# A change to a kernel

A Trainium2 kernel in raw Bass. Each change is traced through the code before it is run; then its result is given, and at the end why.

## The inputs

From the reference program:

~~~python
D_MODEL = 1024
BATCH = 1
SEQ = 512
DEPTH = 2
MIX_WIDTH = D_MODEL
M_HEADS = 4
M_HEAD_DIM = (MIX_WIDTH // 2) // M_HEADS
M_WIDTH = M_HEADS * M_HEAD_DIM
A_HEADS = 8
A_HEAD_DIM = (MIX_WIDTH - M_WIDTH) // A_HEADS
A_WIDTH = A_HEADS * A_HEAD_DIM
D_FF = 4 * D_MODEL
CONV_WIDTH = 5
M_CHUNK = 64
DILATED_PATTERNS = ((128, 1), (512, 4), (2048, 16))
BAND_BLOCK = 64
ROPE_THETA = 10000.0
NORM_EPS = 1e-6
NEG_INF = -1e30
IN_SPLITS = (M_WIDTH, M_WIDTH, M_WIDTH, M_WIDTH, 2 * M_HEADS, 2 * M_HEADS, A_WIDTH, A_WIDTH, A_WIDTH)
IN_WIDTH = 4 * M_WIDTH + 4 * M_HEADS + 3 * A_WIDTH
DEPTH_2 = 1
CTX_LEN = 256
GRID_W = 64
N_MOD = 6
EPS = 1e-6
DA_HEADS = 8
DA_QK = 64
DA_V = 2 * DA_QK
DA_QK_COLS = DA_HEADS * 2 * DA_QK
DA_WIDTH = DA_HEADS * DA_V
ROPE_FREQS = DA_QK // 4
Q_BLOCK = 128
RW_HEADS = 16
RW_HEAD = 64
RW_WIDTH = RW_HEADS * RW_HEAD
RW_W_LORA = 64
RW_A_LORA = 64
RW_G_LORA = 128
RW_SHIFT_CH = 3 * RW_WIDTH + RW_W_LORA + RW_A_LORA + RW_G_LORA
L2_EPS = 1e-12
def setup_inputs(seed=0):
    out = dict(first_inputs(seed))
    for name, value in second_inputs(seed + 1).items():
        if name != "x":
            out[name + "_2"] = value
    return out
def setup_inputs(seed=0):
    import zlib
    import numpy as np
    out = dict(_drawn_inputs(seed))
    spreads = {}
    factors = {'gate_i_b': 8.0,
     'head_norm_g': 3.387,
     'b_mod_2': 3.077,
     'norm1_g_2': 3.926,
     'q_norm_g_2': 25.964,
     'k_norm_g_2': 25.741,
     'diff_out_g_2': 39.896,
     'rw_w_up_2': 5.708,
     'rw_a_up_2': 4.034,
     'rw_ln_g_2': 54.44,
     'rw_ln_b_2': 64.0,
     'norm2_g_2': 24.112,
     'diff_lambda_2': 3.581,
     'rw_a0_2': 2.791}
    for name, (base, spread) in spreads.items():
        noise = np.random.default_rng([zlib.crc32(name.encode()), seed]).standard_normal(out[name].shape)
        drawn = base * np.exp(spread * noise) if base else spread * noise
        out[name] = jnp.asarray(drawn.astype(out[name].dtype))
    for name, factor in factors.items():
        out[name] = (out[name] * factor).astype(out[name].dtype)
    return out
~~~

## The kernel

This version passes the check below. Parts that the changes do not touch are left out, as marked.

~~~python
from contextlib import ExitStack
import concourse.bass as bass
from concourse import mybir
F32 = mybir.dt.float32
F32R = mybir.dt.float32r
U32 = mybir.dt.uint32
I32 = mybir.dt.int32
ALU = mybir.AluOpType
ACT = mybir.ActivationFunctionType
AX = mybir.AxisListType
P = 128
D = 1024
DC = D // P
S = 512
ST = S // P
# ... lines 16 to 19 left out
M_HEADS, M_DIM = 4, 128
# ... lines 21 to 30 left out
        self.hi, self.lo = hi, lo
# ... lines 32 to 35 left out
        self.first, self.second, self.n = first, second, n
# ... lines 37 to 47 left out
    def __init__(self, pairs, after, wait=None):
        super().__init__(pairs)
        self.after, self.wait = after, wait
# ... lines 51 to 53 left out
        self.wait = wait
class Share:
    def __init__(self, arena):
        self.arena, self.at = arena, 0
# ... lines 58 to 93 left out
        nc.tensor.transpose(T["psum"][:, BANKS - 1, 0:P], T["ident"][:], T["ident"][:])
# ... lines 95 to 113 left out
        self.block = ExitStack()
        block = self.block.enter_context(self.nc.Block())
# ... lines 116 to 163 left out
        psum, ident = self.T["psum"], self.T["ident"]
# ... lines 165 to 178 left out
            self.nc.vector.scalar_tensor_tensor(self.hT.lo[:, c, :], self.T["psum"][:, c, :], self.gain(c),
                                                self.hT.hi[:, c, :].bitcast(F32), ALU.mult, ALU.subtract
                                                ).then_inc(self.operand_ready, 1)
# ... lines 182 to 231 left out
        before = self.sums_before(m) + which
# ... lines 233 to 253 left out
            nc.vector.tensor_scalar(whole[:, c, :], self.T["psum"][:, c, :], affine[:, 0, c:c + 1],
                                    affine[:, 1, c:c + 1], ALU.mult, ALU.add).then_inc(self.whole_ready, 1)
# ... lines 256 to 259 left out
def gemm_phase(nc, psum, blocks, tail=None, raw_ring=RAW_RING, side=None, early=None, once=False, idle=None):
# ... lines 261 to 422 left out
def hybrid_layer(nc, l, T):
    psum, ident, x = T["psum"], T["ident"], T["x"]
    cols, stats = T["cols"], T["stats"]
    I = T["in"]
# ... lines 427 to 433 left out
    with ExitStack() as ctx:
        def sb(name, shape, dt=F32):
            return mixing.enter_context(nc.sbuf_tensor(name, shape, dt))
# ... lines 437 to 463 left out
        def heads(acc):
# ... lines 465 to 492 left out
        gemm_phase(nc, psum, blocks, raw_ring=2, side=side, idle=(T, 34))
# ... lines 494 to 501 left out
    def out_groups(half, src, dst):
        def groups(w):
            return [(P, NB, [(src[:, c, t * P:(t + 1) * P], w[:, c, :]) for c in range(DC)],
                     lambda ch, acc, t=t: nc.vector.tensor_tensor(dst[:, t, half * NB:(half + 1) * NB], acc,
# ... lines 506 to 519 left out
        for half in range(2):
# ... lines 521 to 549 left out
        gemm_phase(nc, psum, blocks, tail=low_part, raw_ring=2, idle=(T, 26),
                   side=MlpSide(nc, T, x, xn, gain(8), hT, I["w_mod"][l], T["cond_d"].to_broadcast([P, 2, D]),
                                T["cols_d"][l]))
class MixerPreparation(NormLead):
# ... lines 554 to 589 left out
        for to, src in self.gains:
            nc.gpsimd.dma_start(to, src).then_inc(self.gains_loaded, 16)
        for to, src in self.params:
# ... lines 593 to 598 left out
        for to, src in self.tables:
# ... lines 600 to 676 left out
    def sums(self, dve, chain, d):
        nc, lse, G, E, M, gates = self.nc, self.lse, self.G, self.E, self.M, self.gates[0:4]
        ones = self.T["ones_row"]
# ... lines 680 to 696 left out
def mixer_phase(nc, T, side, qkpad, v_ext, mo, y, aqk, av, qp, rows, wt, slots, yT, weights):
    psum, ident, amask = T["psum"], T["ident"], T["amask"]
    maskF, maskB, maxima_d = T["maskF"], T["maskB"], T["maxima_d"]
    M_SCALE, A_SCALE = M_DIM ** -0.5, A_DIM ** -0.5
    UNITS = A_HEADS * ST
# ... lines 702 to 707 left out
    with ExitStack() as ctx:
        def sb(name, shape, dt=F32):
            return ctx.enter_context(nc.sbuf_tensor(name, shape, dt))
# ... lines 711 to 738 left out
        with Phase(nc, names) as (
# ... lines 740 to 851 left out
            def _(dve):
# ... lines 853 to 868 left out
                def weigh(v):
                    h, j, d, n = unit(v)
                    lo, hi = span(d, j)
# ... lines 872 to 918 left out
                def scale(u):
# ... lines 920 to 962 left out
            def _(act):
                chain = Chain(act, act_step)
                def memory_weights(v):
                    h, j, d, n = unit(v)
                    bias = gcol[:, 0, d, j, h:h + 1]
# ... lines 968 to 973 left out
                    lo, hi = ((j + 1) * P, S) if d == 0 else (0, j * P)
                    ins = nc.scalar.activation(we[:, v % 4, own], wt[:, n % 2, own], ACT.Exp, bias=bias)
                    if hi > lo:
                        ins = nc.scalar.activation(we[:, v % 4, lo:hi], rows[:, n % 4, lo:hi], ACT.Exp, bias=bias,
                                                   scale=-1.0)
# ... lines 979 to 983 left out
                def roots(first, last):
                    nc.scalar.activation(ss[:, 1, first * ST:last * ST], ss[:, 0, first * ST:last * ST], ACT.Sqrt,
                                         bias=eps[:], scale=1.0 / M_DIM).then_inc(m_root_taken, 1)
# ... lines 987 to 1033 left out
def constants():
# ... lines 1035 to 1044 left out
    qq, kk = np.arange(S)[:, None], np.arange(S)[None, :]
# ... lines 1046 to 1050 left out
CTX = 256
CT = CTX // P
N_ALL = CTX + S
AT = N_ALL // P
# ... lines 1055 to 1066 left out
def modulation_phase(nc, T, x, xn, sb):
    I, psum, affine, gate_rows, ident = T["in"], T["psum"], T["affine"], T["gate_rows"], T["ident"]
# ... lines 1069 to 1073 left out
    ones, st, st6 = sb("ones_all", [P, P]), sb("final_stats", [P, 4, ST]), sb("norm_stats", [P, 4, AT])
# ... lines 1075 to 1182 left out
class HeadNorm(Side):
# ... lines 1184 to 1191 left out
        self.nc, self.ident, self.sq = nc, T["ident"], sq
# ... lines 1193 to 1244 left out
    def scale(self, dve, chain, n):
# ... lines 1246 to 1263 left out
        for half in range(2):
# ... lines 1265 to 1272 left out
class ModulatedHeads(HeadNorm):
# ... lines 1274 to 1280 left out
        self.psum, self.affine, self.xn, self.whole, self.hT = T["psum"], T["affine"], xn, whole, hT
# ... lines 1282 to 1316 left out
    def quarter_vector(self, dve, chain, q):
        for c in range(QC * q, QC * q + QC):
            dve.wait_ge(self.transposed, c + 1)
            self.modulate(self.whole[:, c, CTX:], self.psum[:, c, :], 0, c).then_inc(self.whole_ready, 1)
# ... lines 1321 to 1336 left out
    def scalar(self, act, chain, b, g):
        HeadNorm.scalar(self, act, chain, b, g)
        if b == 0 and g in self.CTX_AT:
# ... lines 1340 to 1342 left out
            self.nc.scalar.copy(self.hT.hi[:, both, 0:CTX], self.whole[:, both, 0:CTX]).then_inc(self.ctx_high, 1)
# ... lines 1344 to 1375 left out
def diff_attention_phase(nc, T, qT, kT, v, neg, qp, oa, sq, gates_d, weights):
    psum, ident = T["psum"], T["ident"]
    SCALE = DA_QK ** -0.5
    UNITS = DA_HEADS * ST
    with ExitStack() as ctx:
        def sb(name, shape, dt=F32):
            return ctx.enter_context(nc.sbuf_tensor(name, shape, dt))
# ... lines 1383 to 1391 left out
        with Phase(nc, names) as (block, scores0_ready, scores1_ready, max0_taken, max1_taken, probs0_ready,
# ... lines 1393 to 1490 left out
            def _(act):
                def probs(m):
                    def step(u):
# ... lines 1494 to 1496 left out
                        nc.scalar.activation(pr[:, u % 4, m, :], S_of(m), ACT.Exp, bias=nm[:, m, u:u + 1],
                                             scale=SCALE, accum_out=ls[:, m, u:u + 1]).then_inc(probs_ready[m], 1)
                    return step
                def scale(u):
                    act.wait_ge(weights_ready, u + 1)
                    p1 = pr[:, u % 4, 1, :]
                    nc.scalar.activation(p1, p1, ACT.Copy, scale=ri[:, 2, u % 4:u % 4 + 1]).then_inc(scaled, 1)
# ... lines 1504 to 1513 left out
class MixerSpill(Side):
# ... lines 1515 to 1519 left out
        self.nc, self.R, self.zt, self.lo2, self.lora, self.gd = nc, R, zt, lo2, lora, gd
        self.loads = loads
        self.oa, self.sq, self.og, self.oaT_d, self.ident = heads
        self.tiles = [(b, self.OWN[g], R["zr_d"][4 * b + g], S) for b in range(2) for g in range(4)]
        for which, to in enumerate(("zk_d", "zv_d")):
# ... lines 1525 to 1532 left out
    def head_turns(self, h):
        rows = [(self.oa[:, i, h * P:(h + 1) * P], self.ident[:]) for i in range(ST)]
        def evac(ch, acc):
            return self.nc.scalar.activation(self.turned(h), acc.rearrange("p (i q) -> p i q", i=ST), ACT.Copy,
                                             scale=self.og[:])
        return (P, S, Turns(rows, lambda pe: pe.wait_ge(self.rows_scaled, h + 1)), evac, "a")
    def lead_vector(self, dve, chain):
        nc, sq, og = self.nc, self.sq, self.og
        nc.vector.tensor_scalar(sq[:, 1, :], sq[:, 0, :], 1.0 / P, EPS, ALU.mult, ALU.add).then_inc(self.mean_ready, 1)
        dve.wait_ge(self.root_taken, 1)
        nc.vector.reciprocal(sq[:, 0, :], sq[:, 2, :]).then_inc(self.inverse_ready, 1)
        nc.vector.tensor_scalar(og[:], og[:], 1.0 - LAM_INIT, None, ALU.mult).then_inc(self.inverse_ready, 1)
    def lead_scalar(self, act, chain):
        act.wait_ge(self.mean_ready, 1)
        self.nc.scalar.activation(self.sq[:, 2, :], self.sq[:, 1, :], ACT.Sqrt).then_inc(self.root_taken, 1)
# ... lines 1548 to 1552 left out
    def quarter_scalar(self, act, chain, q):
        if q == QUARTERS - 1:
            act.wait_ge(self.inverse_ready, 2)
# ... lines 1556 to 1563 left out
        nc, R = self.nc, self.R
        for dst, src in self.loads:
            nc.gpsimd.dma_start(dst, src).then_inc(self.constants_loaded, 16)
        for n, (b, g, to, width) in enumerate(self.tiles):
# ... lines 1568 to 1598 left out
def rwkv_phase(nc, T, R, lora, gd, ob_d, weights, chunks, last_stored):
    psum, ident, cst = T["psum"], T["ident"], R["cst"]
    I = T["in"]
    UNITS = 2 * DC
    EVEN, ODD = 0, 1
    LO, HI = (0, 512), (512, N_ALL)
    MERGE = 3
    orders = [list(range(NCH)), list(range(CCH - 1, -1, -1)) + list(range(NCH - 1, CCH - 1, -1))]
    zr, zk, zv = R["zr"], R["zk"], R["zv"]
    prm, up, gup = R["prm"], R["up"], R["gup"]
    kk, kr, nrm, dec, Lc, eR, aa = (R[n] for n in ("kk", "kr", "nrm", "dec", "Lc", "eR", "aa"))
    qr, wb, wk, vv = R["qr"], R["wb"], R["wk"], R["v"]
    X, U, AT, Y = R["X"], R["U"], R["AT"], R["Y"]
# ... lines 1612 to 1617 stand in the diff
    def flat(ap):
        return ap.rearrange("p c t -> p (c t)")
    def mask(ap):
        return ap.rearrange("p (c t) -> p c t", c=1).to_broadcast([P, 4, L_CH])
    def level(d, lv):
        return mask(cst["level"][:, d, lv, :].bitcast(U32))
    def strict(d):
        return mask(cst["strict"][:, d, :])
    def incl(d):
        return mask(cst["incl"][:, d, :])
# ... lines 1628 to 1630 left out
        for at in halves:
            last = nc.tensor.matmul(out[at], lhsT[at], rhs[at], start=start, stop=stop)
        return last
    def norm_bank(g, half):
        return (6, 5)[half] if g == 0 else 7
# ... lines 1636 to 1639 left out
    def stages(i):
        build = i if 0 <= i < UNITS else None
        scan = i - 1 if 0 <= i - 1 < UNITS else None
# ... lines 1643 to 1646 left out
        return build, scan, prep, norm, tile, final
    ITERATIONS = range(-1, UNITS + 2)
    SLOTS_ = 36
    TURNED_AT = {13: 0, 15: 1, 17: 2}
    scan_order = ((0, 1, 2), (0, 2, 1))
# ... lines 1652 to 1680 stand in the diff
                return cst["power"][:].to_broadcast([P, n])
            def presets(u):
                if u >= 3:
                    pool.wait_ge(n_ready, 12 * (u - 2))
# ... lines 1685 to 1696 stand in the diff
                build, scanned, prep, norm, tile, final = stages(i)
                if prep:
                    presets(prep)
                if final is not None:
                    inverse_deviations(final)
                if norm is not None:
                    inverse_norms(norm)
        @block.sync
        def _(sp):
            for g in range(DC + MERGE):
# ... lines 1707 to 1718 left out
                if g < DC:
                    if g >= 2:
                        sp.wait_ge(k_ready, 2 * (g - 1))
                        sp.wait_ge(r_ready, 2 * (g - 1))
# ... lines 1723 to 1730 stand in the diff
                    if g:
                        sp.wait_ge(v_turned, 3 * g)
                        sp.wait_ge(bonus_ready, g)
                    sp.dma_start(zv[:, L_CH:], R["zv_d"][g]).then_inc(v_loaded, 16)
                    sp.dma_start(zv[:, 0:L_CH], R["zv_d"][g, :, N_ALL - L_CH:]).then_inc(v_loaded, 16)
# ... lines 1736 to 1739 left out
        def _(pe):
# ... lines 1741 to 1806 left out
            def scan(k, u):
                n, step = divmod(k, 3)
                g, d = divmod(u, 2)
                c = orders[d][n]
                at = slice(c * L_CH, (c + 1) * L_CH)
                W, N, S_ = psum[:, 4, 0:L_CH], psum[:, 4, L_CH:2 * L_CH], psum[:, 5, 0:L_CH]
                v = vv[:, g % 2, c]
                if step == 0:
                    if n == 0:
                        pe.wait_ge(gram_k_read, 3 * u + 3)
                        pe.wait_ge(v_copied, 7 * (g + 1))
                        pe.wait_ge(y_final, 3 * u + 3)
                        if u:
                            pe.wait_ge(n_copied, 12 * u)
                    last = by_head(W, BT[:, u % 2, c], v, True, n == 0)
                    if n:
                        pe.wait_ge(s_copied, 11 * u + n)
                        last = by_head(W, qr[:, u % 3, 0, at], Ss[:, n % 2], False, True)
                    last.then_inc(w_ready, 1)
                elif step == 1:
                    pe.wait_ge(w_copied, 12 * u + n + 1)
                    by_head(N, Y[:, u % 3, c], Ww[:], True, True).then_inc(n_ready, 1)
                else:
                    if n < NCH - 1:
                        if n == 0:
                            pe.wait_ge(bt_copied, 3 * u + 3)
                            pe.wait_ge(kt_copied, 3 * u + 3)
                        by_head(S_, kt[:, u % 2, c], v, True, False)
                        if n:
                            by_head(S_, cst["eye"], Ss[:, n % 2], False, False)
                        pe.wait_ge(n_copied, 12 * u + n + 1)
                        by_head(S_, bt[:, u % 2, c], Nn[:], False, True).then_inc(s_ready, 1)
                    if n >= CCH:
                        x_ = c - CCH
                        first, last_ = d == 0 and n == CCH, d == 1 and n == NCH - 1
                        if first and g:
                            pe.wait_ge(y_taken, g)
                        y = psum[:, 6, x_ * L_CH:(x_ + 1) * L_CH]
                        by_head(y, vv[:, g % 2, c], Cc[:, u % 2, x_], first, False)
                        by_head(y, Ss[:, n % 2], qr[:, u % 3, 1, at], False, False)
                        pe.wait_ge(n_copied, 12 * u + n + 1)
                        by_head(y, Nn[:], Dd[:, u % 2, x_], False, last_).then_inc(y_done, 1)
            def lora_product(k, u):
                w, half = divmod(k // 2, 2)
                g, d = divmod(u, 2)
                lo, hi = (LO, HI)[half]
                if k == 0:
                    pe.wait_ge(up_loaded, 16 * (g + 1))
# ... lines 1855 to 1861 stand in the diff
                        pe.wait_ge(opened, 4 * u)
                else:
                    pe.wait_ge(opened, 4 * u + k // 2)
                nc.tensor.matmul(psum[:, 7, 0:hi - lo], up[:, w, d, :], lora[:, lo:hi], start=True, stop=True
                                 ).then_inc(lora_up, 1)
            def tile_product(k, g, u):
                if k == 9:
                    if u is not None:
                        pe.wait_ge(opened, 4 * u + 4)
                    pe.wait_ge(rk_ready, g + 1)
                    nc.tensor.matmul(psum[:, 7, :], cst["ones"][:], rk[:], start=True, stop=True
                                     ).then_inc(bonus_sums, 1)
                elif k in TURNED_AT:
                    b = TURNED_AT[k]
                    if b == 0:
                        pe.wait_ge(v_loaded, 32 * (g + 1))
                        pe.wait_ge(bonus_ready, g + 1)
                    else:
                        pe.wait_ge(v_copied, 7 * g + 1 + 2 * b)
                    for i in range(4):
# ... lines 1882 to 1899 stand in the diff
                    if u is not None:
                        pe.wait_ge(opened, 4 * u + 4)
                    elif g == DC - 1:
                        pe.wait_ge(ob_ready, g)
                    else:
                        pe.wait_ge(v_copied, 7 * DC)
                    nc.tensor.matmul(psum[:, 7, :], cst["ones"][:], yb[:], start=True, stop=True
                                     ).then_inc(mean_ready, 1)
# ... lines 1908 to 1933 stand in the diff
                        tile_product(k, tile, prep)
                    if norm is not None:
                        norm_product(k, norm)
                    if final is not None:
                        final_product(k, final, prep)
        @block.scalar
        def _(act):
# ... lines 1941 to 1954 left out
            def scan(k, u):
                n, step = divmod(k, 3)
                c = orders[u % 2][n]
                if step == 0:
                    act.wait_ge(w_ready, 12 * u + n + 1)
                    nc.scalar.copy(Ww[:], psum[:, 4, 0:L_CH]).then_inc(w_copied, 1)
                elif step == 1:
                    act.wait_ge(n_ready, 12 * u + n + 1)
                    if n > CCH:
                        act.wait_ge(y_done, 8 * u + n - CCH)
                    elif n == 0 and u:
                        act.wait_ge(y_done, 8 * u)
                    nc.scalar.copy(Nn[:], psum[:, 4, L_CH:2 * L_CH]).then_inc(n_copied, 1)
                elif n < NCH - 1:
                    if n == 0:
                        act.wait_ge(pl_ready, u + 1)
                    act.wait_ge(s_ready, 11 * u + n + 1)
                    nc.scalar.activation(Ss[:, (n + 1) % 2], psum[:, 5, 0:L_CH], ACT.Copy, scale=pl[:, u % 3, c:c + 1]
                                         ).then_inc(s_copied, 1)
            def open_lora(k, u):
                w, half = divmod(k // 2, 2)
                g, d = divmod(u, 2)
                lo, hi = (LO, HI)[half]
# ... lines 1978 to 1981 left out
                nc.scalar.activation((dec, aa)[w][:, lo:hi], psum[:, 7, 0:hi - lo], ACT.Tanh, scale=0.5,
                                     bias=prm[:, g, 10 + 2 * w + d:11 + 2 * w + d]).then_inc(opened, 1)
            def exps(k, u):
                if k == 7:
                    act.wait_ge(less_ready, u + 1)
                    nc.scalar.activation(dec[:], dec[:], ACT.Exp, scale=-DECAY).then_inc(exps_ready, 1)
                elif k == 8:
                    if u:
                        act.wait_ge(pl_ready, u)
                    nc.scalar.activation(eR[:], Lc[:], ACT.Exp, scale=-DECAY).then_inc(exps_ready, 1)
                else:
                    nc.scalar.activation(Lc[:], Lc[:], ACT.Exp, scale=DECAY).then_inc(exps_ready, 1)
            def tile_copies(k, g):
# ... lines 1995 to 1999 left out
                nc.scalar.copy(vv[64:P, g % 2, batch(b), :], turned[64:P, :, 1, :]).then_inc(v_copied, 1)
                if b:
                    nc.scalar.copy(vv[0:64, g % 2, 4 * b - 1:4 * b + 3, :], turned[0:64, :, 0, :]).then_inc(v_copied, 1)
                else:
                    nc.scalar.copy(vv[0:64, g % 2, 0:3, :], turned[0:64, 1:4, 0, :]).then_inc(v_copied, 1)
                    nc.scalar.copy(vv[0:64, g % 2, NCH - 1, :], turned[0:64, 0, 0, :]).then_inc(v_copied, 1)
            def norm_steps(k, g):
                if k == 17:
                    act.wait_ge(kr_ready, g + 1)
                    if g:
# ... lines 2010 to 2020 stand in the diff
                    if g:
                        act.wait_ge(ob_ready, g)
# ... lines 2023 to 2035 stand in the diff
                exps(k, 0)
# ... lines 2037 to 2048 stand in the diff
                        exps(k, prep)
                    if tile is not None and k in TURNED_AT:
                        tile_copies(k, tile)
                    if norm is not None:
                        norm_steps(k, norm)
                    if final is not None:
                        final_steps(k, final)
        @block.vector
        def _(dve):
# ... lines 2058 to 2104 left out
            def prepare(k, u):
# ... lines 2106 to 2111 left out
                elif k == 3:
                    dve.wait_ge(shares_ready, u + 1)
                    nc.vector.tensor_tensor_scan(run(Lc[:]), cst["reset"][:], run(dec[:]), 0.0, ALU.mult, ALU.add
                                                 ).then_inc(sums_ready, 1)
                elif k == 4:
                    dve.wait_ge(sums_ready, u + 1)
# ... lines 2118 to 2130 stand in the diff
                    dve.wait_ge(exps_ready, 3 * u + 1)
                    if u >= 3:
                        dve.wait_ge(w_ready, 12 * (u - 2))
                    nc.vector.tensor_tensor(qr[:, u % 3, 0], kk[:], dec[:], ALU.mult).then_inc(q_ready, 1)
                elif k == 13:
# ... lines 2136 to 2138 left out
                    nc.vector.tensor_tensor(qr[:, u % 3, 1, CTX:N_ALL], zr[:, g % 2], eR[:, CTX:], ALU.mult).then_inc(r_ready, 1)
                elif k == 15:
# ... lines 2141 to 2144 left out
                    nc.vector.scalar_tensor_tensor(wb[:], cells(nrm[:]), -0.5, cells(Lc[:]), ALU.mult, ALU.mult).then_inc(wb_ready, 1)
                elif k == 23:
# ... lines 2147 to 2150 left out
                elif k == 22:
                    if u >= 3:
                        dve.wait_ge(s_copied, 11 * (u - 2))
                    nc.vector.tensor_copy(pl[:, u % 3, :], cells(eR[:])[:, :, (L_CH - 1) * (1 - d)]
# ... lines 2155 to 2161 stand in the diff
                    dve.wait_ge(bonus_sums, g + 1)
                    dve.wait_ge(v_loaded, 32 * (g + 1))
                    nc.vector.tensor_tensor(bonus[:, g % 2, :], psum[:, 7, :], zv[:, L_CH + CTX:], ALU.mult
# ... lines 2165 to 2175 stand in the diff
                    nc.vector.scalar_tensor_tensor(yb[:], psum[:, 7, :], -1.0 / 64, yb[:], ALU.mult, ALU.add
                                                   ).then_inc(centred, 1)
# ... lines 2178 to 2194 stand in the diff
                        dve.wait_ge(ob_stored[g % 2], 16 * (g // 2))
                    nc.vector.tensor_tensor(ob_tile(g), yb[:], psum[:, 7, :], ALU.mult).then_inc(ob_ready, 1)
# ... lines 2197 to 2203 stand in the diff
                    if build is not None:
                        solve(k, build)
                    if build is not None:
# ... lines 2207 to 2209 left out
                    if tile is not None and k in (6, 11):
                        bonuses(k, tile)
                    if prep is not None and (prep or k > 4):
# ... lines 2213 to 2226 left out
        self.first, self.stored = first, stored
# ... lines 2228 to 2270 left out
        first = {0: 0, 4: DC, 6: 2 * DC, 8: 3 * DC}
# ... lines 2272 to 2287 left out
def rwkv_constants():
# ... lines 2289 to 2305 left out
    out["eye"] = (row == col).astype(f)
    tt = np.arange(N_ALL)
    out["reset"] = np.broadcast_to((tt % L_CH != 0).astype(f), (P, N_ALL)).copy()
# ... lines 2309 to 2314 stand in the diff
    f = np.float32
    inv = (f(10000.0) ** (-np.arange(16, dtype=f) / f(16))).astype(f)
    tok = np.arange(S)
    C = np.ones((N_ALL, 2, 2, 16), f)
    Sn = np.zeros((N_ALL, 2, 2, 16), f)
    for a, pos in enumerate((tok // 64, tok % 64)):
        ang = pos.astype(f)[:, None] * inv
        C[CTX:, a, :, :] = np.cos(ang)[:, None, :]
        Sn[CTX:, a, 0, :] = -np.sin(ang)
        Sn[CTX:, a, 1, :] = np.sin(ang)
# ... lines 2325 to 2328 left out
        def sb(name, shape, dt=F32):
            return ctx.enter_context(nc.sbuf_tensor(name, shape, dt))
# ... lines 2331 to 2340 left out
        self.nc, self.psum, self.qT, self.sel, self.gate = nc, T["psum"], qT, sel, gate
# ... lines 2342 to 2351 left out
        self.hi = sb("pos_hi", [P, 2, TOPK], U32)
# ... lines 2353 to 2378 left out
        first = self.top[:, 0, :].rearrange("p (a o) -> p a o", o=1).to_broadcast([P, TOPK, TOPK])
# ... lines 2380 to 2384 left out
        nc, hi, hif, pick, found = self.nc, self.hi, self.hif, self.pick, self.found
# ... lines 2386 to 2411 left out
def expert_phase(nc, T, x, h, hT, search, sel, gate, out, sb):
    I, psum, ident, stats = T["in"], T["psum"], T["ident"], T["stats"]
# ... lines 2414 to 2433 left out
    with Phase(nc, [f"row_landed{i}" for i in range(RB)] + [f"wq_landed{i}" for i in range(WR)] +
# ... lines 2435 to 2495 left out
        def _(dve):
# ... lines 2497 to 2500 left out
            def inverse(a, b):
                nc.vector.reciprocal(stats[:, 2, a:b], stats[:, 1, a:b]).then_inc(inverse_ready, 1)
            def first_tile():
# ... lines 2504 to 2509 left out
                dve.wait_ge(inverse_ready, 1)
# ... lines 2511 to 2516 left out
                dve.wait_ge(squared, ST - 1)
# ... lines 2518 to 2585 left out
        def _(act):
            def whole(t, c):
                nc.scalar.activation(hT[:, c, own(t)], chunk(t, c), ACT.Identity, bias=shift_of[:, c:c + 1],
                                     scale=scale_of[:, c:c + 1]).then_inc(whole_ready, 1)
# ... lines 2590 to 2593 left out
            def scaled_row(t):
                if t == 1:
                    act.wait_ge(inverse_ready, 2)
# ... lines 2597 to 2606 left out
            def take_later(g):
                act.wait_ge(later_ready, g + 1)
                j, tokens = group(g)
# ... lines 2610 to 2643 left out
            for b in range(ST * NBT):
# ... lines 2645 to 2648 left out
                for i in range(BATCH):
# ... lines 2650 to 2652 left out
                    nc.scalar.activation(diag[:, n % (2 * BATCH), :], ident[:], ACT.Copy,
                                         scale=g2[:, b % 2, i:i + 1]).then_inc(diag_ready, 1)
# ... lines 2655 to 2664 left out
        def _(pe):
# ... lines 2666 to 2704 left out
            def later(g, c):
# ... lines 2706 to 2712 left out
                j, tokens = group(g)
# ... lines 2714 to 2773 left out
def second_block_program(nc, T, out):
    I, psum, ident, x = T["in"], T["psum"], T["ident"], T["x"]
    hT_d, oaT_d, obT_d = (nc.dram_tensor(n, [P, DC, S], F32, kind="Internal").ap()
                          for n in ("hT_spill", "oaT_spill", "obT_spill"))
    x_d = nc.dram_tensor("x_spill", [P, ST, D], F32, kind="Internal").ap()
# ... lines 2779 to 2783 left out
        def sb(name, shape, dt=F32):
            return s.enter_context(nc.sbuf_tensor(name, shape, dt))
# ... lines 2786 to 2790 left out
    with ExitStack() as stage:
        def sb(name, shape, dt=F32):
            return stage.enter_context(nc.sbuf_tensor(name, shape, dt))
# ... lines 2794 to 2815 left out
        with ExitStack() as att:
# ... lines 2817 to 2819 left out
            sq = sba("head_squares", [P, D])
            whole = k.rearrange("p t n -> p (t n)").rearrange("p (c n) -> p c n", c=DC)
            heads = ModulatedHeads(nc, T, q, k, room, sq, (ropes, gains), v, whole, hT, (x_d, x[:]), hT_d,
# ... lines 2823 to 2863 left out
        cst = {n: share.take(list(I["rwc_" + n].shape)[1:]) for n in T["rwc_names"]}
        R = {"cst": cst, "prm": share.take([DC, 16]), "up": share.take([2, 2, P]), "gup": share.take([DC, P]),
# ... lines 2866 to 2913 left out
    with ExitStack() as rw:
        def sb(name, shape, dt=F32):
            return rw.enter_context(nc.sbuf_tensor(name, shape, dt))
        R["zr"] = sb("zr_tile", [P, 2, S])
        R["zk"] = sb("zk_tile", [P, 2, N_ALL])
        R["zv"] = sb("zv_tile", [P, L_CH + N_ALL])
        for n in ("kk", "kr", "nrm", "dec", "Lc", "eR", "aa"):
            R[n] = sb(n + "_tile", [P, N_ALL])
        R["qr"] = sb("qr", [P, 3, 2, N_ALL])
# ... lines 2923 to 2925 left out
            R[n] = sb(n + "_cells", [P, 2, NCH, L_CH])
        R["S"] = sb("S_cells", [P, 2, L_CH])
# ... lines 2928 to 2933 stand in the diff
        R["bonus"], R["ob"], R["sq"] = sb("bonus", [P, 2, S]), sb("ob", [P, 2, S]), sb("sq", [P, S])
        room2 = T["gate_rows"][:].rearrange("p t d -> p (t d)")
# ... lines 2936 to 2941 left out
        rwkv_phase(nc, T, R, lora, gd, obT_d, [(to, I["w_in_2"][12][:, i * QC:(i + 1) * QC, :])
                                                  for i, to in enumerate(first_raw)], first_chunks, last_stored)
    top.close()
    with ExitStack() as mg:
        def sb(name, shape, dt=F32):
            return mg.enter_context(nc.sbuf_tensor(name, shape, dt))
        first = sbuf_split(mg, nc, "merge_operand", [P, DC, S])
# ... lines 2949 to 2991 left out
        gemm_phase(nc, psum, blocks, raw_ring=2, side=side, early=first_raw, once=True, idle=(T, 24))
        nc.clear_and_free_semaphores([last_stored])
    peer_phases(nc, T, x, out)
def program(nc, I, consts, out):
    with ExitStack() as ctx:
        def sb(name, shape, dt=F32):
            return ctx.enter_context(nc.sbuf_tensor(name, shape, dt))
# ... lines 2999 to 3001 left out
        T["ident"] = sb("ident_sb", [P, P])
        T["stats"] = sb("stats", [P, 4, ST])
        T["one"] = sb("one", [P, 1])
        with ExitStack() as first:
# ... lines 3006 to 3024 left out
            with Phase(nc, ["x_loaded", "ident_loaded", "ones_set", "cond_loaded", "cond_opened", "cond_stored"]) as (
# ... lines 3026 to 3038 left out
                def _(sp):
                    for t in range(ST):
                        sp.dma_start(T["x"][:, t, :], I["x"][:, t, :]).then_inc(x_loaded, 16)
                    sp.dma_start(T["ident"][:], consts["ident"]).then_inc(ident_loaded, 16)
# ... lines 3043 to 3123 left out
    arrays, I, C = {}, {}, {}
# ... lines 3125 to 3132 left out
~~~

## The check

Each version is built for the chip and then run in the instruction-level simulator with its race detector on. The run must end, and the outputs must be finite and agree with the reference within bounds. A version can fail by a data race, a semaphore race, a deadlock, NaN or inf, wrong values, a read of memory that it has not written, or a refusal by the build. The simulator fills memory that was never written with NaN and refuses most reads of bytes that still belong to an earlier tile.

## Change 1, to the kernel above

~~~diff
--- before.py
+++ after.py
@@ -1612,6 +1612,7 @@
     BT, bt, kt, Cc, Dd = R["BT"], R["bt"], R["kt"], R["C"], R["D"]
     Ss, Ww, Nn, pl = R["S"], R["W"], R["N"], R["pl"]
     bonus, rk, yb, sq, ob = R["bonus"], R["rk"], R["yb"], R["sq"], R["ob"]
+    inv_k, inv_y = R["inv_k"], R["inv_y"]
     halves = (slice(0, 64), slice(64, P))
     def cells(ap):
         return ap.rearrange("p (c t) -> p c t", t=L_CH)
@@ -1652,29 +1653,28 @@
     def solve_step(k):
         lv, j = divmod(k - 3, 6)
         return lv + 1, j // 3, j % 3
-    names = ["rk_loaded0", "rk_loaded1", "v_loaded", "up_loaded", "ob_stored0", "ob_stored1",
+    names = ["rk_loaded", "v_loaded", "up_loaded", "ob_stored0", "ob_stored1",
              "lora_up", "gram_b", "gram_k", "b_turned", "k_turned", "u_ready", "z_ready", "w_ready", "n_ready",
              "s_ready", "y_done", "norm_sums", "bonus_sums", "v_turned", "mean_ready", "var_ready",
              "gate_ready",
              "opened", "shares_ready", "exps_ready", "y_preset", "u_copied", "bt_copied", "kt_copied", "w_copied",
-             "n_copied", "s_copied", "squared", "norm_copied", "v_copied", "var_copied",
+             "n_copied", "s_copied", "squared", "norm_copied", "norms_spread", "deviations_spread", "v_copied", "var_copied",
              "sums_ready", "less_ready", "b_ready", "a_ready", "k_ready", "q_ready", "r_ready", "wb_ready", "wk_ready",
              "pl_ready", "y_opened", "at_ready", "d_ready", "x_opened", "x_done", "y_back", "y_final", "gram_k_read",
              "kr_ready", "kk_ready", "rk_ready", "bonus_ready", "y_taken", "centred", "sq_ready",
              "normed", "inverse_ready", "ln_inverse", "scaled", "added", "ob_ready", "weights_loaded"]
     with Phase(nc, names) as (
-            block, rk_loaded0, rk_loaded1, v_loaded, up_loaded, ob_stored0, ob_stored1,
+            block, rk_loaded, v_loaded, up_loaded, ob_stored0, ob_stored1,
             lora_up, gram_b, gram_k, b_turned, k_turned, u_ready, z_ready, w_ready, n_ready,
             s_ready, y_done, norm_sums, bonus_sums, v_turned, mean_ready, var_ready,
             gate_ready,
             opened, shares_ready, exps_ready, y_preset, u_copied, bt_copied, kt_copied, w_copied,
-            n_copied, s_copied, squared, norm_copied, v_copied, var_copied,
+            n_copied, s_copied, squared, norm_copied, norms_spread, deviations_spread, v_copied, var_copied,
             sums_ready, less_ready, b_ready, a_ready, k_ready, q_ready, r_ready, wb_ready, wk_ready,
             pl_ready, y_opened, at_ready, d_ready, x_opened, x_done, y_back, y_final, gram_k_read,
             kr_ready, kk_ready, rk_ready, bonus_ready, y_taken, centred, sq_ready,
             normed, inverse_ready, ln_inverse, scaled, added, ob_ready, weights_loaded):
         ob_stored = (ob_stored0, ob_stored1)
-        rk_loaded = (rk_loaded0, rk_loaded1)
         @block.gpsimd
         def _(pool):
             def power(n):
@@ -1685,12 +1685,11 @@
                 for b in range(3):
                     nc.gpsimd.tensor_copy(Y[:, u % 3, batch(b)], mask(cst["eye"])).then_inc(y_preset, 1)
             def inverse_norms(g):
-                for half, (lo, hi) in enumerate((LO, HI)):
-                    pool.wait_ge(norm_copied, 2 * g + half + 1)
-                    nc.gpsimd.tensor_tensor(nrm[:, lo:hi], nrm[:, lo:hi], power(hi - lo), ALU.pow).then_inc(inverse_ready, 1)
+                pool.wait_ge(norm_copied, g + 1)
+                nc.gpsimd.tensor_tensor(inv_k[:], inv_k[:], power(12), ALU.pow).then_inc(inverse_ready, 1)
             def inverse_deviations(g):
                 pool.wait_ge(var_copied, g + 1)
-                nc.gpsimd.tensor_tensor(sq[:], sq[:], power(S), ALU.pow).then_inc(ln_inverse, 1)
+                nc.gpsimd.tensor_tensor(inv_y[:], inv_y[:], power(8), ALU.pow).then_inc(ln_inverse, 1)
             presets(0)
             inverse_norms(0)
             for i in ITERATIONS:
@@ -1723,8 +1722,8 @@
                         sp.wait_ge(rk_ready, g - 1)
                     if g == 0:
                         sp.dma_start(up[:], I["rw_up"][g]).then_inc(up_loaded, 16)
-                    sp.dma_start(zk[:, g % 2], R["zk_d"][g]).then_inc(rk_loaded[g % 2], 16)
-                    sp.dma_start(zr[:, g % 2], R["zr_d"][g]).then_inc(rk_loaded[g % 2], 16)
+                    sp.dma_start(zk[:, g % 2], R["zk_d"][g]).then_inc(rk_loaded, 16)
+                    sp.dma_start(zr[:, g % 2], R["zr_d"][g]).then_inc(rk_loaded, 16)
                     if g:
                         sp.wait_ge(lora_up, 8 * g)
                         sp.dma_start(up[:], I["rw_up"][g]).then_inc(up_loaded, 16)
@@ -1855,7 +1854,7 @@
                     if u == 0:
                         pass
                     elif d == 0:
-                        pe.wait_ge(norm_copied, 2 * (g + 1))
+                        pe.wait_ge(kk_ready, 2 * (g + 1))
                     elif g >= 2:
                         pe.wait_ge(ob_ready, g - 1)
                     else:
@@ -1882,18 +1881,31 @@
                         at = (4 * b + i) * L_CH
                         last = nc.tensor.transpose(psum[:, 7, i * P:(i + 1) * P], zv[:, at:at + P], ident[:])
                     last.then_inc(v_turned, 1)
+            def by_token(out, of, first, tokens):
+                for c in range(tokens // P):
+                    last = nc.tensor.matmul(out[:, 2 * c:2 * c + 2], of[:, (first + c) * P:(first + c + 1) * P], cst["heads"],
+                                            start=True, stop=True)
+                return last
+            def by_channel(out, of, first, tokens):
+                for c in range(tokens // P):
+                    for h, at in enumerate(halves):
+                        n = 2 * (first + c) + h
+                        last = nc.tensor.matmul(out[at, c * P:(c + 1) * P], of[:, n:n + 1].to_broadcast([P, 64]), ident[:],
+                                                start=True, stop=True)
+                return last
             def norm_product(k, g):
                 if k == 19:
                     pe.wait_ge(squared, g + 1)
                     if g:
                         pe.wait_ge(v_copied, 7 * g)
-                    nc.tensor.matmul(psum[:, norm_bank(g, 0), :], cst["ones"][:], nrm[:, 0:512], start=True, stop=True
-                                     ).then_inc(norm_sums, 1)
-                elif k == 21:
+                    by_token(psum[:, norm_bank(g, 0), :], nrm, 0, N_ALL).then_inc(norm_sums, 1)
+                elif k == 24:
+                    pe.wait_ge(inverse_ready, g + 1)
+                    by_channel(psum[:, norm_bank(g, 0), :], inv_k, 0, S).then_inc(norms_spread, 1)
+                elif k == 27:
                     if g:
-                        pe.wait_ge(norm_copied, 2 * g + 1)
-                    nc.tensor.matmul(psum[:, norm_bank(g, 1), 0:256], cst["ones"][:], nrm[:, 512:N_ALL], start=True,
-                                     stop=True).then_inc(norm_sums, 1)
+                        pe.wait_ge(kk_ready, 2 * g + 1)
+                    by_channel(psum[:, norm_bank(g, 1), :], inv_k, ST, CTX).then_inc(norms_spread, 1)
             def final_product(k, g, u):
                 if k == 12:
                     pe.wait_ge(y_taken, g + 1)
@@ -1908,26 +1920,30 @@
                 elif k == 16:
                     pe.wait_ge(centred, g + 1)
                     pe.wait_ge(sq_ready, g + 1)
-                    nc.tensor.matmul(psum[:, 7, :], cst["ones"][:], sq[:], start=True, stop=True).then_inc(var_ready, 1)
-                elif k == 19:
-                    pe.wait_ge(var_copied, g + 1)
+                    by_token(psum[:, 7, :], sq, 0, S).then_inc(var_ready, 1)
+                elif k == 20:
+                    pe.wait_ge(ln_inverse, g + 1)
+                    by_channel(psum[:, 7, :], inv_y, 0, S).then_inc(deviations_spread, 1)
+                elif k == 23:
+                    pe.wait_ge(normed, g + 1)
                     nc.tensor.matmul(psum[:, 7, :], gup[:, g, :], gd[:], start=True, stop=True).then_inc(gate_ready, 1)
             idle_turns(nc, T, 24)
             lora_product(0, 0)
             lora_product(2, 0)
             norm_product(19, 0)
-            norm_product(21, 0)
+            norm_product(24, 0)
+            norm_product(27, 0)
             lora_product(4, 0)
             lora_product(6, 0)
             for i in ITERATIONS:
                 build, scanned, prep, norm, tile, final = stages(i)
                 for k in range(SLOTS_):
-                    if scanned is not None:
-                        scan(k, scanned)
                     if build is not None:
                         solve(k, build)
                         if 3 <= k < 12:
                             fill(k, build)
+                    if scanned is not None:
+                        scan(k, scanned)
                     if prep and k in (0, 2, 4, 6):
                         lora_product(k, prep)
                     if tile is not None:
@@ -2010,11 +2026,11 @@
                         act.wait_ge(wb_ready, 2 * g)
                     nc.scalar.activation(nrm[:], kr[:], ACT.Square).then_inc(squared, 1)
                 elif k == 20:
-                    act.wait_ge(norm_sums, 2 * g + 1)
-                    nc.scalar.activation(nrm[:, 0:512], psum[:, norm_bank(g, 0), :], ACT.Identity, bias=cst["tiny"][:]).then_inc(norm_copied, 1)
-                elif k == 22:
-                    act.wait_ge(norm_sums, 2 * g + 2)
-                    nc.scalar.activation(nrm[:, 512:N_ALL], psum[:, norm_bank(g, 1), 0:256], ACT.Identity, bias=cst["tiny"][:]).then_inc(norm_copied, 1)
+                    act.wait_ge(norm_sums, g + 1)
+                    if g:
+                        act.wait_ge(kk_ready, 2 * g)
+                    nc.scalar.activation(inv_k[:], psum[:, norm_bank(g, 0), 0:12], ACT.Identity, bias=cst["tiny"][:]
+                                         ).then_inc(norm_copied, 1)
             def final_steps(k, g):
                 if k == 4:
                     act.wait_ge(y_done, 16 * (g + 1))
@@ -2023,13 +2039,12 @@
                     nc.scalar.copy(yb[:], psum[:, 6, :]).then_inc(y_taken, 1)
                 elif k == 17:
                     act.wait_ge(var_ready, g + 1)
-                    nc.scalar.activation(sq[:], psum[:, 7, :], ACT.Identity, bias=cst["ln_eps"][:], scale=1.0 / 64
+                    nc.scalar.activation(inv_y[:], psum[:, 7, 0:8], ACT.Identity, bias=cst["ln_eps"][:], scale=1.0 / 64
                                          ).then_inc(var_copied, 1)
             open_lora(0, 0)
             norm_steps(17, 0)
             open_lora(2, 0)
             norm_steps(20, 0)
-            norm_steps(22, 0)
             open_lora(4, 0)
             open_lora(6, 0)
             for k in (7, 8, 9):
@@ -2037,12 +2052,12 @@
             for i in ITERATIONS:
                 build, scanned, prep, norm, tile, final = stages(i)
                 for k in range(SLOTS_):
-                    if scanned is not None:
-                        scan(k, scanned)
                     if build is not None:
                         solve(k, build)
                         if 3 <= k < 12:
                             fill(k, build)
+                    if scanned is not None:
+                        scan(k, scanned)
                     if prep and k in (0, 2, 4, 6):
                         open_lora(k, prep)
                     if prep and k in (7, 8, 9):
@@ -2118,13 +2133,13 @@
                     nc.vector.tensor_tensor(dec[:], Lc[:], dec[:], ALU.subtract).then_inc(less_ready, 1)
                 elif k == 7:
                     dve.wait_ge(opened, 4 * u + 4)
-                    dve.wait_ge(kk_ready, g + 1)
+                    dve.wait_ge(kk_ready, 2 * (g + 1))
                     nc.vector.scalar_tensor_tensor(nrm[:], aa[:], 1.0, kk[:], ALU.add, ALU.mult).then_inc(b_ready, 1)
                 elif k == 8:
                     nc.vector.tensor_scalar(aa[:], aa[:], prm[:, g, 15:16], prm[:, g, 9:10], ALU.mult, ALU.add
                                             ).then_inc(a_ready, 1)
                 elif k == 9:
-                    dve.wait_ge(rk_loaded[g % 2], 32 * (g // 2 + 1))
+                    dve.wait_ge(rk_loaded, 32 * (g + 1))
                     dve.wait_ge(a_ready, u + 1)
                     nc.vector.tensor_tensor(aa[:], zk[:, g % 2], aa[:], ALU.mult).then_inc(k_ready, 1)
                 elif k == 12:
@@ -2155,7 +2170,7 @@
                                           ).then_inc(pl_ready, 1)
             def bonuses(k, g):
                 if k == 6:
-                    dve.wait_ge(rk_loaded[g % 2], 32 * (g // 2 + 1))
+                    dve.wait_ge(rk_loaded, 32 * (g + 1))
                     nc.vector.scalar_tensor_tensor(rk[:], zr[:, g % 2], prm[:, g, 6:7], zk[:, g % 2, CTX:], ALU.mult, ALU.mult
                                                    ).then_inc(rk_ready, 1)
                 else:
@@ -2165,11 +2180,14 @@
                                             ).then_inc(bonus_ready, 1)
             def norms(k, g):
                 if k == 11:
-                    dve.wait_ge(rk_loaded[g % 2], 32 * (g // 2 + 1))
+                    dve.wait_ge(rk_loaded, 32 * (g + 1))
                     nc.vector.tensor_scalar(kr[:], zk[:, g % 2], prm[:, g, 4:5], None, ALU.mult).then_inc(kr_ready, 1)
-                elif k == 35:
-                    dve.wait_ge(inverse_ready, 2 * g + 2)
-                    nc.vector.tensor_tensor(kk[:], kr[:], nrm[:], ALU.mult).then_inc(kk_ready, 1)
+                elif k in (25, 28):
+                    half = (k - 25) // 3
+                    lo, hi = (LO, HI)[half]
+                    dve.wait_ge(norms_spread, 2 * g + half + 1)
+                    nc.vector.tensor_tensor(kk[:, lo:hi], kr[:, lo:hi], psum[:, norm_bank(g, half), 0:hi - lo], ALU.mult
+                                            ).then_inc(kk_ready, 1)
             def finals(k, g):
                 if k == 13:
                     dve.wait_ge(mean_ready, g + 1)
@@ -2178,17 +2196,17 @@
                 elif k == 14:
                     dve.wait_ge(centred, g + 1)
                     nc.vector.tensor_tensor(sq[:], yb[:], yb[:], ALU.mult).then_inc(sq_ready, 1)
-                elif k == 30:
-                    dve.wait_ge(ln_inverse, g + 1)
-                    nc.vector.tensor_tensor(yb[:], yb[:], sq[:], ALU.mult).then_inc(normed, 1)
-                elif k == 31:
+                elif k == 21:
+                    dve.wait_ge(deviations_spread, g + 1)
+                    nc.vector.tensor_tensor(yb[:], yb[:], psum[:, 7, :], ALU.mult).then_inc(normed, 1)
+                elif k == 22:
                     dve.wait_ge(normed, g + 1)
                     nc.vector.tensor_scalar(yb[:], yb[:], prm[:, g, 7:8], prm[:, g, 8:9], ALU.mult, ALU.add
                                             ).then_inc(scaled, 1)
-                elif k == 32:
+                elif k == 24:
                     dve.wait_ge(scaled, g + 1)
                     nc.vector.tensor_tensor(yb[:], yb[:], bonus[:, g % 2, :], ALU.add).then_inc(added, 1)
-                elif k == 34:
+                elif k == 26:
                     dve.wait_ge(added, g + 1)
                     dve.wait_ge(gate_ready, g + 1)
                     if g >= 2:
@@ -2197,7 +2215,8 @@
             norms(11, 0)
             for k in (2, 3, 4):
                 prepare(k, 0)
-            norms(35, 0)
+            norms(25, 0)
+            norms(28, 0)
             for i in ITERATIONS:
                 build, scanned, prep, norm, tile, final = stages(i)
                 for k in range(SLOTS_):
@@ -2309,6 +2328,7 @@
     out["tiny"] = np.full((P, 1), 1e-12, f)
     out["ln_eps"] = np.full((P, 1), RW_LN_EPS, f)
     out["power"] = np.full((P, 1), -0.5, f)
+    out["heads"] = (p[:, None] // 64 == np.arange(2)[None, :]).astype(f)
     return out
 def rope_constants():
     import numpy as np
@@ -2928,6 +2948,7 @@
         for n in ("W", "N"):
             R[n] = sb(n + "_cells", [P, L_CH])
         R["pl"] = sb("pl", [P, 3, NCH])
+        R["inv_k"], R["inv_y"] = sb("inverse_norms", [P, 12]), sb("inverse_deviations", [P, 8])
         room = x[:].rearrange("p t d -> p (t d)")
         R["X"], R["U"] = (room[:, i * N_ALL:(i + 1) * N_ALL].rearrange("p (c t) -> p c t", c=NCH) for i in range(2))
         R["rk"], R["yb"] = (room[:, i * S:(i + 1) * S] for i in (6, 7))
~~~

### Trace

1. The diff, hunk by hunk.
   - Aliases `inv_k`, `inv_y` are added.
   - Names: `rk_loaded0/1` become one `rk_loaded`; `norms_spread`, `deviations_spread` are new. List and tuple agree in order.
   - Pool: `pow` now runs on `inv_k` (12 columns) and `inv_y` (8), not on `nrm` and `sq`.
   - SP: the `zk` and `zr` loads all increment `rk_loaded`.
   - PE lora: bank 7 now waits `kk_ready, 2 * (g + 1)`.
   - PE: `by_token` and `by_channel` are new; `norm_product` runs at 19, 24, 27, `final_product` at 12, 16, 20, 23.
   - PE and ACT: `solve`/`fill` now precede `scan` in a slot.
   - ACT: one norm copy at 20 to `inv_k`; the variance copy goes to `inv_y`.
   - DVE: `kk_ready` counts two per tile; loads are awaited as `rk_loaded, 32 * (g + 1)`; `kk` is written at 25 and 28 from PSUM; finals move to 21, 22, 24, 26.
   - Constants gain `heads` [P, 2]; SBUF gains 48 + 32 bytes for the new tensors.

2. Are the new products right? `by_token` gives out[token, 2c+h] as the sum over partitions of `of[p, token] * heads[p, h]`, and `heads` is 1 where p // 64 equals h. For 768 tokens that is 6 chunks, columns 0 to 11, the width of `inv_k`. `by_channel` takes column n = 2(first + c) + h as a repeated stationary [128, 64] and `ident` as moving operand, so out[m, t] = inv[t, n]. LO has first 0 and 4 chunks, n = 0..7; HI has first `ST` = 4 and 2 chunks, n = 8..11. The last column is 11, in range.

3. Does `start=True` several times in a bank destroy results? The Trainium skill's PSUM page states that it clears bits and not data. Every product here is a single matmul on its own columns or 64-partition half, with nothing accumulated afterwards, so the values survive.

4. Are operands legal? The outputs start at partition 0 or 64, at most 128 columns each, fp32 in one bank. The `pow` operands are in SBUF, so the pool never touches PSUM. The DVE product for `kk` has one PSUM input and one SBUF input. Growth is 80 bytes a partition for the two new tensors; the total cannot be formed from the printed lines.

5. Who writes `inv_k` before each access? ACT writes it after `norm_sums, g + 1`; pool waits `norm_copied, g + 1`; PE waits `inverse_ready, g + 1`. For the overwrite at g = 1, ACT waits `kk_ready, 2`, which DVE reaches only after both spreads of g = 0. For `inv_y`, the chain is `var_ready`, `var_copied`, `ln_inverse`, `deviations_spread`; the next ACT write waits a `var_ready` issued on PE after the previous spread, and matmuls complete in program order.

6. Bank use in the norm chain. For g = 0, half 0 uses bank 6 and half 1 bank 5. For g = 1 both use bank 7: PE at 19 writes, ACT reads at 20, and PE at 24 waits `inverse_ready`, which follows that read. PE at 27 waits `kk_ready, 3`, after the DVE read of half 0. The lora product of u = 2g waits `kk_ready, 2 * (g + 1)`, after the HI read. That wait replaces `norm_copied` because the last reader is now DVE.

7. Bank use in the final chain: variance at 16 is read by ACT at 17; the spread at 20 waits `ln_inverse`, behind that read; the gate at 23 waits `normed, g + 1`, behind the DVE read of the spread. The `ob_ready` read follows `gate_ready`. Whether norm and final share an iteration is decided in lines 1643 to 1646, left out; the lora waits (`kk_ready` for d = 0, `ob_ready, g - 1` for d = 1 and g >= 2) suggest alternate iterations.

8. Can the prologue hang? PE issues lora 0, lora 2, then waits `squared, 1`; ACT runs open 0, norm 17, open 2, norm 20. `kr_ready` comes from DVE's `norms(11, 0)` at its start. Pool reaches `inverse_norms(0)` after `presets(0)`, which has no wait for u = 0. PE then gives both spreads, with half 1 in another bank and without a `kk_ready` wait for g = 0. DVE takes both. No cycle appears in the printed lines.

9. Does solve before scan create a cycle? The scan of u = i - 1 needs `gram_k_read`, `y_final` and `bt_copied` of 3u + 3, counts of the preceding build. PE and ACT are swapped alike. The waits inside `solve` are left out, so only the printed side is settled.

10. Do the `rk_loaded` waits still identify their DMAs? SP at g = 0 issues zk[0] (+16), zr[0] (+16), then the two zv loads. At g = 1 the guard `if g >= 2` is false, so the three waits are skipped, and zk[1] and zr[1] follow at once. The waits `lora_up, 8 * g` and `v_turned, 3 * g` come after these two starts. Lines 1707 to 1718 are left out, so an order hidden there cannot be read; none is printed.

11. Four DMAs worth 64 can therefore be in flight on one semaphore. DVE's `norms(11, 0)` waits `rk_loaded, 32` and reads `zk[:, 0]`. Could 32 come from other increments? zk[1] and zr[1] together give 32, and part counts of all four can too. Being on one SP queue does not help: the skill's DMA page says completion is not FIFO per issuing engine, and describes exactly this case, two in-flight DMAs sharing a semaphore, as observed stale data.

12. Did the earlier form close it? There, g = 0 incremented `rk_loaded0` and g = 1 `rk_loaded1`. The next user of `rk_loaded0` was g = 2, held by `k_ready, 2`, `r_ready, 2` and `rk_ready, 1`, all after DVE had passed the wait on 32. The parity split was the ordering.

13. A middle trip: at g = 4 SP waits `k_ready, 6`, `r_ready, 6`, `rk_ready, 3`, which prove tile 2 was consumed, not that tile 3 landed. Loads 3 and 4 overlap, while the wait for tile 3 is 128 and tile 4 raises the total to 160. The last pair is 6 and 7: the wait for tile 6 is 224, and 7 can supply part of it. The fault recurs throughout.

14. Are the neighbours sharing a semaphore also exposed? `up_loaded` is reissued after `lora_up, 8 * g`, and `v_loaded` after `v_turned, 3 * g`, whose PE work waited `v_loaded, 32 * g`. Both remain ordered; only `rk_loaded` lost its separation.

15. Weighing: the norm and deviation rewrite holds up on paper. The merged load semaphore is open from the first consumer wait, and the race is structural rather than a matter of exact timing. The same gap could be named a data race on `zk`, but the mixed increments at the wait of 32 are met first. The expected result is a semaphore race on `rk_loaded`; the left-out SP lines are the main doubt.

Verdict before the run: it fails with a semaphore race (chance of passing: 8 in 100).

### Result

The version failed with a semaphore race.

~~~text
SemaphoreRace: DVE (I-25663) waits for semaphore $101 rk_loaded_10 >= 32, which can be met by SP (I-12361) (incremented it to 16), SP (I-12362) (incremented it to 32) and also by SP (I-12365) (incremented it to 48), SP (I-12366) (incremented it to 64): on hardware the wait may pass after either.
~~~

## Trying a fix

Step 11 found it: DVE's `rk_loaded, 32` wait counts SP's I-12361 and I-12362, the tile 0 loads, but I-12365 and I-12366, the tile 1 loads, can also supply that 32. Step 12 names the cure: one semaphore per parity, at every load and wait.

~~~diff
--- before.py
+++ after.py
@@ -1654,5 +1654,5 @@
         lv, j = divmod(k - 3, 6)
         return lv + 1, j // 3, j % 3
-    names = ["rk_loaded", "v_loaded", "up_loaded", "ob_stored0", "ob_stored1",
+    names = ["rk_loaded0", "rk_loaded1", "v_loaded", "up_loaded", "ob_stored0", "ob_stored1",
              "lora_up", "gram_b", "gram_k", "b_turned", "k_turned", "u_ready", "z_ready", "w_ready", "n_ready",
              "s_ready", "y_done", "norm_sums", "bonus_sums", "v_turned", "mean_ready", "var_ready",
@@ -1665,5 +1665,5 @@
              "normed", "inverse_ready", "ln_inverse", "scaled", "added", "ob_ready", "weights_loaded"]
     with Phase(nc, names) as (
-            block, rk_loaded, v_loaded, up_loaded, ob_stored0, ob_stored1,
+            block, rk_loaded0, rk_loaded1, v_loaded, up_loaded, ob_stored0, ob_stored1,
             lora_up, gram_b, gram_k, b_turned, k_turned, u_ready, z_ready, w_ready, n_ready,
             s_ready, y_done, norm_sums, bonus_sums, v_turned, mean_ready, var_ready,
@@ -1676,4 +1676,5 @@
             normed, inverse_ready, ln_inverse, scaled, added, ob_ready, weights_loaded):
         ob_stored = (ob_stored0, ob_stored1)
+        rk_loaded = (rk_loaded0, rk_loaded1)
         @block.gpsimd
         def _(pool):
@@ -1723,6 +1724,6 @@
                     if g == 0:
                         sp.dma_start(up[:], I["rw_up"][g]).then_inc(up_loaded, 16)
-                    sp.dma_start(zk[:, g % 2], R["zk_d"][g]).then_inc(rk_loaded, 16)
-                    sp.dma_start(zr[:, g % 2], R["zr_d"][g]).then_inc(rk_loaded, 16)
+                    sp.dma_start(zk[:, g % 2], R["zk_d"][g]).then_inc(rk_loaded[g % 2], 16)
+                    sp.dma_start(zr[:, g % 2], R["zr_d"][g]).then_inc(rk_loaded[g % 2], 16)
                     if g:
                         sp.wait_ge(lora_up, 8 * g)
@@ -2140,5 +2141,5 @@
                                             ).then_inc(a_ready, 1)
                 elif k == 9:
-                    dve.wait_ge(rk_loaded, 32 * (g + 1))
+                    dve.wait_ge(rk_loaded[g % 2], 32 * (g // 2 + 1))
                     dve.wait_ge(a_ready, u + 1)
                     nc.vector.tensor_tensor(aa[:], zk[:, g % 2], aa[:], ALU.mult).then_inc(k_ready, 1)
@@ -2171,5 +2172,5 @@
             def bonuses(k, g):
                 if k == 6:
-                    dve.wait_ge(rk_loaded, 32 * (g + 1))
+                    dve.wait_ge(rk_loaded[g % 2], 32 * (g // 2 + 1))
                     nc.vector.scalar_tensor_tensor(rk[:], zr[:, g % 2], prm[:, g, 6:7], zk[:, g % 2, CTX:], ALU.mult, ALU.mult
                                                    ).then_inc(rk_ready, 1)
@@ -2181,5 +2182,5 @@
             def norms(k, g):
                 if k == 11:
-                    dve.wait_ge(rk_loaded, 32 * (g + 1))
+                    dve.wait_ge(rk_loaded[g % 2], 32 * (g // 2 + 1))
                     nc.vector.tensor_scalar(kr[:], zk[:, g % 2], prm[:, g, 4:5], None, ALU.mult).then_inc(kr_ready, 1)
                 elif k in (25, 28):
~~~

Each parity now counts 32 per tile, and its next pair at g + 2 starts only after `k_ready`, `r_ready` and `rk_ready` show that tile g was consumed, so no later load can meet an earlier wait. One semaphore is added. The stopped run may have hidden a fault in the reordered `solve` and `scan`, whose waits are partly left out, or in the new bank 7 hand-overs; the printed chains make passing more likely. Chance of passing: 82 in 100.

The patched version passed the check.

The run confirms that one load semaphore per parity clears the message and lets the rewritten norms, the deviations and the `solve`/`scan` order pass together; none was tested alone, and the patched version was not run on a chip. The patch cures the fault. It gives up only the merged `rk_loaded`, one semaphore more, and keeps the overlap of loads 0 and 1.

## Why change 1 failed

The deciding rule is the DMA page's in the Trainium skill: completion is not FIFO per issuing engine, and DMAs in flight on one semaphore can fill each other's count. Before the change the parity split protected the first wait, since the next load on `rk_loaded0` is held until DVE has passed it. A chip would be exposed too: that page reports stale data observed on trn2 from such sharing. This kernel on a chip: not run.

The trace in hindsight. The trace's forecast of a semaphore race on `rk_loaded` was right, and steps 10 to 12 decided it.

Step 13 is false: "Loads 3 and 4 overlap" and "The fault recurs throughout". PE's lora wait `kk_ready, 2 * (g + 1)` at u = 6, k = 0 requires the norm of tile 3 in an earlier iteration. So DVE passes the wait for 128 at slot 11 before raising `r_ready` to 6 at u = 5, slot 13, and SP's load 4 waits for that 6. Load 7 likewise waits for `r_ready` 12, behind tile 6's wait for 224. Only loads 0 and 1 are open.

Steps 7 and 9 rested partly on left-out lines; the patched version keeps the rewritten norms and the reordering, which settles those doubts for the check only.

To carry over. When DMA loads share one cumulative count, as after merging per-parity semaphores, check the first trips where the reuse guard is skipped: a later tile's load must be ordered either after the consumer's wait for the earlier tile or after the increments which that wait counts. For later trips, follow the guard's increments through the consumer's program order before claiming an overlap.
